# Two transformer layers with dilated, causal and compressed attention and feed-forward

A Trainium2 kernel in Tile, and a series of changes to it. Each change is traced through the code, then its result is given.

The kernel runs DEPTH = 2 layers over 256 tokens, each with an attention part and a feed-forward part. The weights in `ws` arrive through `raw` by DMA; those outside the `w1` units are split into `hi` and `lo` by ScalarE and VectorE, and are multiplied in three matmuls, as in `mm3` or `feat_major`, mostly into `acc` PSUM tiles. Attention work is written as Python generators: `tick` pops one pending weight split, advances every chain in `chains`, then every job in `active`, and admits one more job from `side`. The counters in `ready` and the `take`/`give` pair limit which jobs may proceed, while Tile adds the semaphores and hands out slots at first writes. The jobs share small tags such as `pt` (4 slots), `pT` (5), `drb` (1) and the five `att` PSUM banks.

## The inputs

The reference program's inputs, by name, type and shape:

~~~text
x: float32 [1, 256, 1024]
norm_mix_g: float32 [2, 1024]
w_in: float32 [2, 1024, 7960]
a_q_g: float32 [2, 64]
a_k_g: float32 [2, 64]
b_q_g: float32 [2, 64]
b_k_g: float32 [2, 3, 64]
cmp_pos: float32 [2, 2, 32, 64]
cmp_w1: float32 [2, 2, 2048, 256]
cmp_w2: float32 [2, 2, 256, 64]
w_proj_a: float32 [2, 512, 1024]
w_proj_b: float32 [2, 512, 1024]
w_out: float32 [2, 1024, 1024]
norm_ffn_g: float32 [2, 1024]
w_up: float32 [2, 1024, 5632]
conv_w: float32 [2, 3, 2816]
conv_b: float32 [2, 2816]
w_down: float32 [2, 2816, 1024]
~~~

## The kernel

This version passes the check below. Parts that the changes do not touch are left out, as marked.

~~~python
from collections import deque
from contextlib import ExitStack
import numpy as np
import concourse.bass as bass
import concourse.tile as tile
from concourse import mybir
from concourse._compat import with_exitstack
from concourse.masks import make_identity
F32 = mybir.dt.float32
F32R = mybir.dt.float32r
BF16 = mybir.dt.bfloat16
AF = mybir.ActivationFunctionType
ALU = mybir.AluOpType
AX = mybir.AxisListType
PSUM = bass.MemoryType.PSUM
P = 128
D = 1024
S = 256
DEPTH = 2
DFF = 2816
NFT = DFF // P
EPS = 1e-6
NEG = -1e30
TINY = 1e-30
C_GELU = 0.7978845608028654
UW = 2048
A_SEGS = [(kind, hp, g) for hp in range(4) for kind in "qkv" for g in range(3)]
MERGE_AT = (1, 2, 3, 5)
W1_AT = (5, 6, 8, 10)
ORDER = np.concatenate(
    [np.arange(32) * 4 + r for r in (0, 1, 2, 3)] + [P + np.arange(32) * 4 + r for r in (3, 2, 1, 0)])
HALF = (np.concatenate([ORDER[0:64], ORDER[192:256]]), np.concatenate([ORDER[128:192], ORDER[64:128]]))
# ... lines 33 to 52 left out
N_UNITS = len(layer_units())
FFN_AT = [u[0] for u in layer_units()].index("up")
def _unit_width(u):
    if u[0] == "in" and u[1] == "c11":
        return 4 * 280
    return UW
# ... lines 59 to 69 left out
        def tiles(w):
            k, n = w.shape
            return w.reshape(k // P, P, n).transpose(1, 0, 2).reshape(P, -1)
# ... lines 73 to 92 left out
def shape_tables():
    half = 32
    inv = (np.float32(10000.0) ** (-np.arange(half, dtype=np.float32) / np.float32(half))).astype(np.float32)
    def cs(pos):
        ang = pos.astype(np.float32)[:, None] * inv[None, :]
        c, s = np.cos(ang).astype(np.float32), np.sin(ang).astype(np.float32)
        return np.concatenate([c, c], 1), np.concatenate([-s, s], 1)
# ... lines 100 to 102 left out
    ropec = np.stack([np.tile(cc, (8, 1)), np.tile(sc, (8, 1))], 1)
    def mask(q, k, d=0):
        dist = q[:, None] - k[None, :]
        ok = dist >= 0
        if d:
            ok &= (dist % d == 0) & (dist // d <= P)
        return np.where(ok, 0.0, NEG).astype(np.float32)
    t0, t1 = ORDER[:P], ORDER[P:]
    m2 = np.concatenate(
        [mask(t0, t0, 1), mask(t1, ORDER, 1)] + [mask(h, h, d) for h in HALF for d in (4, 16)]
        + [mask(t1, ORDER)], 1)
    cv = (16 * np.arange(16)[None, :] + 31 <= ORDER[:, None]).astype(np.float32)
    cv = cv.reshape(2, P, 16).transpose(1, 0, 2)
# ... lines 116 to 119 left out
def by_residue(ap, t):
    r = ap.rearrange("p a (i r) -> p a r i", r=4)
    if t == 0:
        return r
    a = [list(z) for z in r.ap]
    off = r.offset + 3 * a[2][0]
    a[2][0] = -a[2][0]
    return bass.AP(tensor=r.tensor, offset=off, ap=a)
def swap_halves(ap):
    r = ap.rearrange("p h (u d) -> p h u d", u=2)
    a = [list(z) for z in r.ap]
    off = r.offset + a[2][0]
    a[2][0] = -a[2][0]
    return bass.AP(tensor=r.tensor, offset=off, ap=a)
@with_exitstack
def block_kernel(ctx, tc, x_in, xo_in, ws, g_norm, g_rope, pos, w2, conv, rope_c, ropec_c, mask_c, misc_c, out):
    nc = tc.nc
    V, A, G, T = nc.vector, nc.scalar, nc.gpsimd, nc.tensor
    com = ctx.enter_context(tc.tile_pool(name="com", bufs=1))
    acc_p = ctx.enter_context(tc.tile_pool(name="acc", bufs=3, space=PSUM))
    att_p = ctx.enter_context(tc.tile_pool(name="att", bufs=5, space=PSUM))
    def acc():
        t = acc_p.tile([P, 512], F32, name="acc")
        return t
    def att():
        t = att_p.tile([P, 512], F32, name="att")
        return t
    x = com.tile([P, 8, S], F32, name="x")
    warm = com.tile([P, 32], F32, name="warm")
    G.memset(warm, 0.0)
    A.activation(warm, warm, AF.Square)
    gain = com.tile([P, 2 * DEPTH, 8], F32, name="gain")
    ones = com.tile([P, P], F32, name="ones")
    G.memset(ones, 1.0)
    ident = com.tile([P, P], F32, name="ident")
    make_identity(nc, ident)
    masks = com.tile([P, 1152], F32, name="masks")
    misc = com.tile([P, 96], F32, name="misc")
    ropec = com.tile([P, 2, 64], F32, name="ropec")
    cossin = com.tile([P, 2, 2, 64], F32, name="cossin")
    cmask = misc[:, 0:32].rearrange("p (t c) -> p t c", t=2)
    cvalid = misc[:, 32:64].rearrange("p (t c) -> p t c", t=2)
    vbd = misc[:, 64:72]
    units = [(l,) + u for l in range(DEPTH) for u in layer_units()]
    split = {}
    nxt = [0]
    ui = [0]
    ffn_pool = [None]
    early = {}
    def load_half(i, c0, w):
        raw = com.tile([P, UW // 2], F32, name="raw", bufs=5)
        nc.sync.dma_start(raw[:, :w], ws[i][:, c0:c0 + w])
        return raw[:, :w]
    def ffn_turn(i):
        ffn_n = i % N_UNITS - FFN_AT
        return ffn_n % 3 == 0
    def prepare(upto):
        while nxt[0] < len(units) and nxt[0] <= upto:
            i = nxt[0]
            u = units[i][1:]
            ffn = u[0] in ("up", "down")
            if ffn and ffn_pool[0] is None:
                return
            if u[0] == "w1":
                split[i] = [load_half(i, c0, UW // 2) for c0 in (0, UW // 2)]
                nxt[0] += 1
                continue
            w = _unit_width(u)
            pool, nb = (ffn_pool[0], 1) if ffn and ffn_turn(i) else (com, 2)
            hi = pool.tile([P, UW], F32R, name="hi", bufs=nb)
            lo = pool.tile([P, UW], F32R, name="lo", bufs=nb)
            for c0 in (0, w // 2):
                if (i, c0) in early:
                    raw = early.pop((i, c0))
                else:
                    raw = load_half(i, c0, w // 2)
                c = slice(c0, c0 + w // 2)
                def halve(h=hi[:, c], l=lo[:, c], r=raw):
                    A.copy(h, r)
                    V.tensor_sub(l, r, h.bitcast(F32))
                pend.append((i, halve))
            split[i] = (hi, lo)
            nxt[0] += 1
    pend = deque()
    def flush(upto):
        while pend and pend[0][0] <= upto:
            pend.popleft()[1]()
    def next_unit(ahead=2):
        i = ui[0]
        ui[0] += 1
        flush(i)
        prepare(i + ahead - 1)
        flush(i)
        if ahead != 2 or units[i][1] in ("up", "down", "out") :
            flush(i + ahead - 1)
        return split.pop(i)
# ... lines 216 to 218 left out
    def advance(gens, g):
        try:
            next(g)
        except StopIteration:
            gens.remove(g)
    def start(g):
        chains.append(g)
        advance(chains, g)
    def tick(depth=5):
        if pend:
            pend.popleft()[1]()
        for g in list(chains):
            advance(chains, g)
        for g in list(active):
            advance(active, g)
        if side and len(active) < depth:
            active.append(side.popleft())
            advance(active, active[-1])
    def drain():
        while side or active or chains:
            tick()
    def mm3(o, a_hi, a_lo, b_hi, b_lo, first, last):
        T.matmul(o, a_hi, b_hi, start=first, stop=False)
        T.matmul(o, a_lo, b_hi, start=False, stop=False)
        T.matmul(o, a_hi, b_lo, start=False, stop=last)
    def split_evac(hi, lo, src):
        A.copy(hi, src)
        V.tensor_sub(lo, src, hi.bitcast(F32))
    sums = {}
    def new_u(pool=com, name="hT"):
        u = pool.tile([P, 2, 8, S], F32R, name=name)
        sums.clear()
        return u
    def feed(u, m, gi, permute, src=None):
        src = x if src is None else src
        xm = src[:, m]
        gc = gain[:, gi, m:m + 1]
        if not permute:
            A.activation(u[:, 0, m], xm, AF.Copy, scale=gc)
            V.scalar_tensor_tensor(u[:, 1, m], xm, gc, u[:, 0, m].bitcast(F32), op0=ALU.mult, op1=ALU.subtract)
        else:
            for t in range(2):
                tok = slice(t * P, (t + 1) * P)
                v = by_residue(src[:, m:m + 1, tok], t)[:, 0]
                hi, lo = [u[:, i, m, tok].rearrange("p (r i) -> p r i", r=4) for i in range(2)]
                A.activation(hi, v, AF.Copy, scale=gc)
                V.scalar_tensor_tensor(lo, v, gc, hi.bitcast(F32), op0=ALU.mult, op1=ALU.subtract)
        if m == 0:
            sums["acc"] = com.tile([P, S], F32, name="acc2", bufs=1)
        sq = sums["acc"] if m == 0 else com.tile([P, S], F32, name="sq", bufs=2)
        if src is not x and m < 4:
            G.tensor_tensor(sq, xm, xm, op=ALU.mult)
        else:
            A.activation(sq, xm, AF.Square)
        if m == 0:
            return
        if m < 7:
            G.tensor_add(sums["acc"], sums["acc"], sq)
            return
        fin = com.tile([P, S], F32, name="fin", bufs=1)
        if not permute:
            V.tensor_add(fin, sums["acc"], sq)
        else:
            for t in range(2):
                tok = slice(t * P, (t + 1) * P)
                V.tensor_add(fin[:, tok].rearrange("p (r i) -> p r i", r=4), by_residue(sums["acc"][:, None, tok], t)[:, 0],
                             by_residue(sq[:, None, tok], t)[:, 0])
        sums["fin"] = fin
    def rstd_col():
        ps = att()
        for t in range(2):
            T.matmul(ps[:, t:t + 1], sums["fin"][:, t * P:(t + 1) * P], ones[:, 0:1], start=True, stop=True)
        r = com.tile([P, 3, 2], F32, name="rstd", bufs=2)
        V.tensor_scalar(r[:, 0], ps[:, 0:2], 1.0 / D, EPS, op0=ALU.mult, op1=ALU.add)
        G.tensor_tensor(r[:, 1], r[:, 0], mhalf[:, 0:2], op=ALU.pow)
        V.tensor_scalar(r[:, 2], r[:, 1], 0.5, None, op0=ALU.mult)
        dg = com.tile([P, S], F32, name="dg", bufs=1)
        for t in range(2):
            V.tensor_scalar(dg[:, t * P:(t + 1) * P], ident, r[:, 1, t:t + 1], None, op0=ALU.mult)
        sums["dg"] = dg
        return r
    def rstd_row():
        ps = att()
        T.matmul(ps[:, 0:S], ones, sums["dg"], start=True, stop=True)
        rb = com.tile([P, S], F32, name="rb", bufs=1)
        A.copy(rb, ps[:, 0:S])
        return rb
    def run(mms, hooks={}):
        for i, f in enumerate(mms):
            if i in hooks:
                hooks[i]()
            f()
    def feat_major(o, hi, lo, src, ms, nk):
        todo = []
        for k in range(nk):
            todo += [(o, hi[:, k, ms], src[:, 0, k], k == 0, False), (o, hi[:, k, ms], src[:, 1, k], False, False),
                     (o, lo[:, k, ms], src[:, 0, k], False, k == nk - 1)]
        return [lambda a=a: T.matmul(a[0], a[1], a[2], start=a[3], stop=a[4]) for a in todo]
    def attention_layer(l, pool, hT):
        def rsqrt8(o, ss, n, up):
            V.tensor_scalar(ss, ss, up / 64.0, up * EPS, op0=ALU.mult, op1=ALU.add)
            G.tensor_tensor(o, ss, mhalf[:, :n], op=ALU.pow)
# ... lines 321 to 323 left out
        tabs = pool.tile([P, 2, 2, 5, 64], F32, name="tabs")
        if l == 0:
            nc.sync.dma_start(cossin, rope_c.rearrange("p (a t d) -> p a t d", a=2, t=2))
        gr = pool.tile([P, 2, 6, 64], F32, name="gr", tag="pt", bufs=4)
        nc.sync.dma_start(gr, bass.AP(tensor=g_rope.tensor, offset=g_rope.offset + l * 768, ap=[[0, P], [1, 768]])
                    .rearrange("p (a k d) -> p a k d", a=2, k=6))
        post = pool.tile([P, 2, 16], F32, name="post")
        nc.sync.dma_start(post, pos[l].rearrange("p (a j) -> p a j", a=2))
        w2t = pool.tile([P, 2, 2, 64], F32, name="w2t")
        nc.sync.dma_start(w2t, w2[l].rearrange("p (a b d) -> p a b d", a=2, b=2))
        for a in range(2):
            G.tensor_tensor(tabs[:, a], cossin[:, a, :, None, :].to_broadcast([P, 2, 5, 64]),
                            gr[:, a, None, 0:5, :].to_broadcast([P, 2, 5, 64]), op=ALU.mult)
        tabc = pool.tile([P, 2, 64], F32, name="tabc")
        G.tensor_tensor(tabc, ropec, gr[:, :, 5, :], op=ALU.mult)
        qscA = pool.tile([P, 2, 4, 3, 2], F32, name="qscA")
        qscH = pool.tile([P, 2, 4, 2, 2], F32, name="qscH")
        qscB = pool.tile([P, 2, 8], F32, name="qscB")
        qS = pool.tile([P, 2, 4, S], F32R, name="qS")
        bigF = pool.tile([P, 2, 16, 2, 16], F32, name="F", tag="bigF", bufs=1)
        def big(n, tag):
            t = pool.tile([P, 2, 4, S], F32R, name=n, tag=tag, bufs=1)
            return t
        gs = pool.tile([P, 2, 3, 8], F32, name="gs")
        kS = pool.tile([P, 2, 4, S], F32R, name="kS")
        vB = pool.tile([P, 2, 2, P], F32, name="vB")
        kraw = pool.tile([P, 2, 2, P], F32, name="kraw", tag="qraw", bufs=4)
        craw = pool.tile([P, 2, 4, 64], F32, name="craw", tag="pt", bufs=4)
        oT = {}
        qkT, vA = {}, {}
        nrm = {}
        def scaled(dst, src, t, r=slice(0, P)):
            A.activation(dst, src, AF.Copy, scale=nrm["col"][r, 1, t:t + 1])
        ready = {"b": 0, "o": 0, "t": 0, 0: 0, 1: 0, 2: 0, 3: 0}
        def rope_run(raw, kind, t, nh, ksc, fin):
            t1 = pool.tile([P, 8, 64], F32, name="t1", bufs=4)[:, :nh]
            A.activation(t1, raw, AF.Square)
            yield
            ss = pool.tile([P, 2, 8], F32, name="rss", bufs=4)
            V.tensor_reduce(ss[:, 0, :nh], t1, axis=AX.X, op=ALU.add)
            rk = ss[:, 1, :nh] if ksc is None else ksc
            rsqrt8(rk, ss[:, 0, :nh], nh, 1.0 if ksc is None else 64.0)
            yield
            for _ in range(3 if ksc is None else 0):
                yield
            if ksc is None:
                V.tensor_tensor(raw, raw, rk[:, :, None].to_broadcast([P, nh, 64]), op=ALU.mult)
            t2 = pool.tile([P, 8, 64], F32, name="t2", bufs=1)[:, :nh]
            V.tensor_tensor(t1, raw, tabs[:, 0, t, kind, None, :].to_broadcast([P, nh, 64]), op=ALU.mult)
            V.tensor_tensor(t2.rearrange("p h (u d) -> p h u d", u=2), swap_halves(raw),
                            tabs[:, 1, t, kind].rearrange("p (u d) -> p u d", u=2)[:, None].to_broadcast([P, nh, 2, 32]),
                            op=ALU.mult)
            V.tensor_add(t1, t1, t2)
            yield
            yield
            fin(t1)
        def chunk_in(c, ncols, post_fn):
            ps = [acc(), acc()]
            for kh in range(2):
                hi, lo = next_unit(1 if c == "c10" and kh == 1 else 2)
                hi = hi[:, :4 * ncols].rearrange("p (k n) -> p k n", k=4)
                lo = lo[:, :4 * ncols].rearrange("p (k n) -> p k n", k=4)
                for t in range(2):
                    for k in range(4):
                        kk = kh * 4 + k
                        tok = slice(t * P, (t + 1) * P)
                        mm3(ps[t][:, :ncols], hT[:, 0, kk, tok], hT[:, 1, kk, tok], hi[:, k], lo[:, k],
                            kh == 0 and k == 0, kh == 1 and k == 3)
                    if kh == 1:
                        if c == "c10" and t == 0:
                            nrm["col"] = rstd_col()
                        post_fn(t, ps[t])
                    tick()
                if c in range(9) and 2 * c + kh in W1_AT:
                    w1_unit(W1_AT.index(2 * c + kh))
        def post_c10(t, ps):
            scaled(craw[:, t], ps[:, 0:256].rearrange("p (a d) -> p a d", d=64), t)
            scaled(kraw[:, t, 0], ps[:, 256:384], t)
            scaled(vB[:, t, 0], ps[:, 384:512], t)
            rope_b(0, t)
        def post_c11(t, ps):
            scaled(kraw[:, t, 1], ps[:, 0:128], t)
            scaled(vB[:, t, 1], ps[:, 128:256], t)
            A.activation(gs[:, t], ps[:, 256:280].rearrange("p (a h) -> p a h", a=3), AF.Tanh,
                         scale=nrm["col"][:, 2, t:t + 1])
            V.tensor_scalar(gs[:, t], gs[:, t], 0.5, 0.5, op0=ALU.mult, op1=ALU.add)
            rope_b(1, t)
        def rope_b(b, t):
            def fin(r):
                rd = pool.tile([P, 2, 2, 64], F32, name="rd", tag="t2", bufs=1)
                V.tensor_copy(rd, r[:, 0:2, None, :].to_broadcast([P, 2, 2, 64]))
                ps = att()
                for kv in range(2):
                    T.transpose(ps[:, kv * P:(kv + 1) * P], rd[:, kv].rearrange("p a d -> p (a d)"), ident)
                tok = slice(t * P, (t + 1) * P)
                split_evac(kS[:, 0, 2 * b:2 * b + 2, tok], kS[:, 1, 2 * b:2 * b + 2, tok],
                           ps[:, :256].rearrange("p (a q) -> p a q", a=2))
                ready["b"] += 1
            start(rope_run(kraw[:, t, b].rearrange("p (h d) -> p h d", d=64), 3 + b, t, 2, None, fin))
        def post_bq(t, ps):
            raw = pool.tile([P, 8, 64], F32, name="qraw", bufs=4)
            scaled(raw, ps.rearrange("p (h d) -> p h d", d=64), t)
            def fin(r):
                p2 = att()
                for s in range(4):
                    T.transpose(p2[:, s * P:(s + 1) * P], r[:, 2 * s:2 * s + 2].rearrange("p a d -> p (a d)"), ident)
                tok = slice(t * P, (t + 1) * P)
                for a in range(2):
                    r, w = slice(64 * a, 64 * a + 64), slice(64 - 64 * a, P - 64 * a)
                    split_evac(qS[r, a, :, tok], qS[w, a, :, tok], p2[r].rearrange("p (a q) -> p a q", a=4))
                ready["b"] += 1
            start(rope_run(raw, 2, t, 8, qscB[:, t], fin))
        def post_a(c):
            segs = A_SEGS[4 * c:4 * c + 4]
            runs = []
            for i, (kind, hp, g) in enumerate(segs):
                if runs and runs[-1][0] == kind and runs[-1][1] == hp:
                    runs[-1][4] += 1
                else:
                    runs.append([kind, hp, g, i, 1])
            def post(t, ps):
                tok = slice(t * P, (t + 1) * P)
                raw = None
                for kind, hp, g, i, n in runs:
                    src = ps[:, i * P:(i + n) * P]
                    gs_ = list(range(g, g + n))
                    if kind == "v":
                        if hp not in vA:
                            vA[hp] = pool.tile([P, 2, 3, P], F32, name="vA", bufs=2)
# ... lines 453 to 461 left out
                    if (kind, hp) not in qkT:
                        qkT[kind, hp] = pool.tile([P, 3, S], F32, name="qkT", bufs=4)
                    dst = qkT[kind, hp]
                    raw = pool.tile([P, 8, 64], F32, name="qraw", bufs=4)
                    scaled(raw[:, :2 * n], src.rearrange("p (h d) -> p h d", d=64), t)
                    ksc = None if kind == "k" else qscA[:, t, hp, g:g + n].rearrange("p a b -> p (a b)")
                    def fin(r, dst=dst, g=g, n=n, kind=kind, hp=hp):
                        p2 = att()
                        for s in range(n):
                            T.transpose(p2[:, s * P:(s + 1) * P],
                                        r[:, 2 * s:2 * s + 2].rearrange("p a d -> p (a d)"), ident)
                        p2 = p2[:, :n * P].rearrange("p (a q) -> p a q", a=n)
                        if g == 0:
                            A.copy(dst[:, 0, tok], p2[:, 0])
                        if g + n > 1:
                            g1 = max(g, 1)
                            for half in range(2):
                                b = 64 * (half ^ t)
                                A.copy(dst[:, g1:g + n, half * P + b:half * P + b + 64], p2[:, g1 - g:, b:b + 64])
                                if kind == "q":
                                    G.tensor_copy(qscH[b:b + 64, half, hp, g1 - 1:g + n - 1],
                                                  qscA[b:b + 64, t, hp, g1:g + n])
                        ready[hp] += n
                    start(rope_run(raw[:, :2 * n], 0 if kind == "q" else 1, t, 2 * n, ksc, fin))
            return post
        def rev2(ap):
            a = [list(z) for z in ap.ap]
            off = ap.offset + a[-1][0]
            a[-1][0] = -a[-1][0]
            return bass.AP(tensor=ap.tensor, offset=off, ap=a)
        def col_pair(o, mms, first, last):
            for i, (out_ap, v, p) in enumerate(mms):
                for h in range(2):
                    r = slice(64 * h, 64 * h + 64)
                    T.matmul(out_ap(o[r]), v(h), p[h], start=first and i == 0, stop=last and i == len(mms) - 1)
        def transposed(pt, b0, b1):
            p2 = att()
            for i in range(b0, b1):
                T.transpose(p2[:, (i - b0) * P:(i - b0 + 1) * P], pt[:, i * P:(i + 1) * P], ident)
            n = b1 - b0
            e = pool.tile([P, 4, P], F32, name="pT", bufs=5)
            A.copy(e[:, 0:n], p2[:, :n * P].rearrange("p (a q) -> p a q", a=n))
            return e
        free = {"pt": 4, "pT": 5}
        def take(tag, n):
            while free[tag] < n:
                yield
            free[tag] -= n
        def give(tag, n):
            free[tag] += n
        def spread(drb):
            ps = att()
            for i in range(2):
                T.transpose(ps[:, i * P:(i + 1) * P], drb[:, i].rearrange("p a d -> p (a d)"), ident)
            sc = pool.tile([P, S], F32, name="sc", bufs=1)
            A.copy(sc, ps[:, 0:S])
            return sc
        def job_a(hp):
# ... lines 520 to 522 left out
            mx = pool.tile([P, 2, 7], F32, name="mx", bufs=2)
            nb = pool.tile([P, 2, 4], F32, name="nb", bufs=2)
            ds = pool.tile([P, 2, 4], F32, name="ds", bufs=2)
            dr = pool.tile([P, 2, 2], F32, name="dr", bufs=2)
# ... lines 527 to 529 left out
            pts = []
            def maxes(src, a, c, o, w, scale, m):
                V.tensor_tensor_reduce(out=pts[a][:, o:o + w], in0=src[:, c:c + w], in1=masks[:, o:o + w], scale=scale,
                                       scalar=-3e38, op0=ALU.add, op1=ALU.max, accum_out=mx[:, a, m:m + 1])
            def qk_seq():
                s0 = [att(), att()]
                for q0, k1, c0 in ((0, P, 0), (P, S, P)):
                    for a in range(2):
                        T.matmul(s0[a][:, c0:c0 + k1], qT[rows[a], 0, q0:q0 + P], kT[rows[a], 0, 0:k1],
                                 start=True, stop=True)
                return s0
            def qk_dil():
                s1 = [att(), att()]
                for half in range(2):
                    tok = slice(half * P, (half + 1) * P)
                    for g in (1, 2):
                        c0 = (2 * half + g - 1) * P
                        for a in range(2):
                            T.matmul(s1[a][:, c0:c0 + P], qT[rows[a], g, tok], kT[rows[a], g, tok],
                                     start=True, stop=True)
                return s1
            def max_seq(s0):
                for a in range(2):
                    pt = pool.tile([P, 896], F32, name="pt", bufs=4)
                    pts.append(pt)
                    maxes(s0[a], a, 0, 0, P, qscA[:, 0, hp, 0, a:a + 1], 0)
                    maxes(s0[a], a, P, P, S, qscA[:, 1, hp, 0, a:a + 1], 3)
            def max_dil(s1):
                for a in range(2):
                    for half in range(2):
                        for g in (1, 2):
                            i = 2 * half + g - 1
                            maxes(s1[a], a, i * P, 384 + i * P, P, qscH[:, half, hp, g - 1, a:a + 1], 3 * half + g)
# ... lines 563 to 580 left out
            yield
            V.tensor_tensor(dr[lo], ds[lo, :, 0:2], ds[lo, :, 2:4], op=ALU.add)
            V.tensor_tensor(dr[up], ds[up, :, 0:2], rev2(ds[up, :, 2:4]), op=ALU.add)
            V.reciprocal(dr, dr)
            drb = pool.tile([P, 2, 2, 64], F32, name="drb", bufs=1)
            V.tensor_copy(drb, dr.rearrange("p a t -> p t a")[:, :, :, None].to_broadcast([P, 2, 2, 64]))
            yield from take("pT", 2)
            e = [transposed(pts[a], 0, 4) for a in range(2)]
            yield
            sc = spread(drb)
            o = att()
            def vh(t, g):
                return lambda h: va[:, t, g, 64 * h:64 * h + 64]
            def halved(half):
                def f(z):
                    z = z[:, 0:S].rearrange("p (s c) -> p s c", c=64)
                    return z[:, 0:4:3] if half == 0 else z[:, 1:3]
                return f
            def half_p(i, half):
                v = [e[h][:, i].rearrange("p (s c) -> p s c", c=64) for h in range(2)]
                return v if half == 0 else [rev_seg(z) for z in v]
            col_pair(o, [(lambda z: z[:, 0:S], vh(0, 0), [e[h][:, 0:2].rearrange("p a q -> p (a q)") for h in range(2)]),
                         (lambda z: z[:, P:S], vh(1, 0), [e[h][:, 2] for h in range(2)]),
                         (halved(0), vh(0, 1), half_p(3, 0))], True, False)
            give("pT", 2)
            yield from take("pT", 2)
            e = [transposed(pts[a], 4, 7) for a in range(2)]
            give("pt", 2)
            yield
            col_pair(o, [(halved(0), vh(0, 2), half_p(0, 0)), (halved(1), vh(1, 1), half_p(1, 1)),
                         (halved(1), vh(1, 2), half_p(2, 1))], False, True)
            give("pT", 2)
            yield
            res = pool.tile([P, S], F32, name="res", bufs=1)
            V.tensor_tensor(res, o[:, 0:S], sc, op=ALU.mult)
            split_evac(oT["a"][:, 0, hp], oT["a"][:, 1, hp], res)
        def rev_seg(ap):
            a = [list(z) for z in ap.ap]
            off = ap.offset + a[1][0]
            a[1][0] = -a[1][0]
            return bass.AP(tensor=ap.tensor, offset=off, ap=a)
        def job_b(hp, t):
            while ready["b"] < 6:
                yield
            nk = P * (t + 1)
            tok = slice(t * P, (t + 1) * P)
            kv = hp // 2
            mx = pool.tile([P, 2, 4], F32, name="mxb", bufs=4)
            d = pool.tile([P, 2, 2, 2], F32, name="db", bufs=6)
            e = []
            def qk(a):
                s = att()
                for i in range(2):
                    T.matmul(s[:, :2 * nk].rearrange("p (b k) -> p b k", b=2), qS[:, a, hp, tok], kS[:, i, kv:4:2, 0:nk],
                             start=i == 0, stop=i == 1)
                return s
            def softmax(a, s):
                pt = pool.tile([P, 896], F32, name="pt", bufs=4)
                for b in range(2):
                    V.tensor_tensor_reduce(out=pt[:, b * nk:(b + 1) * nk], in0=s[:, b * nk:(b + 1) * nk],
                                           in1=masks[:, 896 * t:896 * t + nk],
                                           scale=qscB[:, t, 2 * hp + a:2 * hp + a + 1],
                                           scalar=-3e38, op0=ALU.add, op1=ALU.max, accum_out=mx[:, a, b:b + 1])
                V.tensor_scalar(mx[:, a, 2:4], mx[:, a, 0:2], -1.0, None, op0=ALU.mult)
                for b in range(2):
                    A.activation(pt[:, b * nk:(b + 1) * nk], pt[:, b * nk:(b + 1) * nk], AF.Exp,
                                 bias=mx[:, a, 2 + b:3 + b], accum_out=d[:, 0, b, a:a + 1])
                return pt
            yield from take("pt", 1)
            s0 = qk(0)
            yield
            p0 = softmax(0, s0)
            s1 = qk(1)
            yield
            yield from take("pT", 2)
            e.append(transposed(p0, 0, 2 * (t + 1)))
            p1 = softmax(1, s1)
            yield
            yield
            V.reciprocal(d[:, 1], d[:, 0])
            V.tensor_tensor(d[:, 1], d[:, 1], gs[:, t, 1:3, 2 * hp:2 * hp + 2], op=ALU.mult)
            drb = pool.tile([P, 2, 2, 64], F32, name="drb", bufs=1)
            V.tensor_copy(drb, d[:, 1, :, :, None].to_broadcast([P, 2, 2, 64]))
            e.append(transposed(p1, 0, 2 * (t + 1)))
            give("pt", 1)
            yield
            sc = spread(drb)
            o = att()
            for b in range(2):
                col_pair(o, [(lambda z, b=b: z[:, b * P:(b + 1) * P],
                              lambda h, b=b, kt=kt: vB[:, kt, b, kv * 64:(kv + 1) * 64],
                              [e[h][:, b * (t + 1) + kt] for h in range(2)]) for kt in range(t + 1)], True, True)
            give("pT", 2)
            yield
            ob = pool.tile([P, S], F32, name="res", bufs=1)
            V.tensor_tensor(ob, o[:, 0:S], sc, op=ALU.mult)
            V.tensor_add(ob_all()[:, hp, tok], ob[:, 0:P], ob[:, P:S])
            ready["o"] += 1
        def ob_all():
            if "ob" not in hps:
                hps["ob"] = pool.tile([P, 4, S], F32, name="ob_all")
            return hps["ob"]
        Fc = {}
        hps = {}
        pad = pool.tile([P, 16], F32, name="pad")
        G.memset(pad, 0.0)
        oT["a"] = big("oTa", "bigA")
        def job_cmp1():
            for kv in range(2):
                ps = att()
                dup = pool.tile([P, 2, 2, 2, 64], F32, name="cdup", tag="pT", bufs=5)
                for h in range(2):
                    V.tensor_copy(dup[:, h], craw[:, :, 2 * kv + h, None, :].to_broadcast([P, 2, 2, 64]))
                for h in range(2):
                    for t in range(2):
                        T.transpose(ps[:, (2 * h + t) * P:(2 * h + t + 1) * P],
                                    dup[:, h, t].rearrange("p a d -> p (a d)"), ident)
                T2 = pool.tile([P, 2, 264], F32, name="T2", tag="pt", bufs=4)
                for t in range(2):
                    src = ps.rearrange("p (h t r i) -> p h t r i", h=2, t=2, r=4)[:, :, t]
                    for u in range(2):
                        c0 = t * P + 1 - u
                        A.copy(by_residue(T2[64 * u:64 * u + 64, :, c0:c0 + P], t), src[64 * u:64 * u + 64])
                if kv == 0:
                    hps["F"] = bigF
                Fv = hps["F"][:, kv]
                G.memset(Fv[:, :, :, 15:16], 0.0)
                for h in range(2):
                    tv = T2[:, h, 1:1 + S].rearrange("p (c j u) -> p u j c", j=8, u=2)
                    for jh in range(2):
                        V.tensor_tensor(Fv[:, 8 * jh:8 * jh + 8, h, 0:15], tv[:, 0, :, jh:15 + jh],
                                        post[:, kv, 8 * jh:8 * jh + 8, None].to_broadcast([P, 8, 15]), op=ALU.add)
                Fc[kv] = Fv
                yield
        def w1_unit(w):
            while len(Fc) < 2:
                tick()
            if w == 0:
                hps["ps"] = att()
            ps = hps["ps"]
            for jp, half in enumerate(next_unit()):
                wv = half.rearrange("p (u v n) -> p u v n", u=2, v=2)
                for kv in range(2):
                    for u in range(2):
                        r = 64 * kv + 32 * u
                        jj = 4 * w + 2 * jp + u
                        T.matmul(ps[r:r + 32, 0:256], hps["F"][:, kv, jj].rearrange("p h c -> p (h c)"), wv[:, u, kv],
                                 start=jj < 2, stop=jj >= 14)
            if w < 3:
                return
            hid = pool.tile([P, 256], F32, name="hid", bufs=1)
# ... lines 732 to 734 left out
        def job_cmp2():
# ... lines 736 to 741 left out
            gl = pool.tile([P, 4, P], F32, name="gl", tag="pT", bufs=5)
# ... lines 743 to 752 left out
            hr = pool.tile([P, 4, P], F32, name="hr", tag="pT", bufs=5)
# ... lines 754 to 758 left out
            cs = pool.tile([P, 4, P], F32, name="cs", tag="vA", bufs=2)
# ... lines 760 to 765 left out
            ss = pool.tile([P, 2], F32, name="css")
# ... lines 767 to 778 left out
            kf = pool.tile([P, 2, P], F32R, name="kf", tag="hid", bufs=1)
            split_evac(kf[:, 0], kf[:, 1], ps[:, :P])
            vcb = pool.tile([P, 8, 64], F32, name="vcb", tag="vA", bufs=2)
# ... lines 782 to 791 left out
            es = pool.tile([P, 16, 16], F32, name="es", tag="pt", bufs=4)
# ... lines 793 to 797 left out
            sm = pool.tile([P, 3, 16], F32, name="sm")
# ... lines 799 to 814 left out
            eT = pool.tile([P, S], F32, name="eT", tag="hid", bufs=1)
# ... lines 816 to 868 left out
        for ab in "ba":
# ... lines 870 to 872 left out
            for u in range(2):
# ... lines 874 to 880 left out
                if ab == "a" and u == 0:
                    mT = com.tile([P, 2, 8, S], F32R, name="hT")
# ... lines 883 to 914 left out
    def ffn_up(l, pool, u, act):
        cw = pool.tile([P, NFT, 4], F32, name="cw")
        nc.sync.dma_start(cw, conv[l].rearrange("p (f i) -> p f i", i=4))
        box = {}
        def unit(hooks, first=False):
            hi, lo = [z.rearrange("p (k n) -> p k n", k=8) for z in next_unit(3)]
            p1 = acc()
            outs = [p1[:, 0:S], att()[:, 0:S] if first else p1[:, S:]]
            lists = [feat_major(outs[mt], hi, lo, u, slice(mt * P, (mt + 1) * P), 8) for mt in range(2)]
            if first:
                mms = [f for i in range(0, 24, 3) for ls in lists for f in ls[i:i + 3]]
            else:
                mms = lists[0] + lists[1]
            run(mms, hooks)
            return outs if first else [p1]
        def post_g(c, p1):
            z = pool.tile([P, 2, S], F32, name="z", bufs=3)
            g = pool.tile([P, 2, S], F32, name="g", bufs=2)
# ... lines 933 to 947 left out
        def second(c, pg):
            return {10: lambda: post_g(c, pg)}
# ... lines 950 to 980 left out
    with tc.tile_pool(name="start", bufs=1, reuse_waits="tile") as pool:
        xo = pool.tile([P, 8, S], F32, name="xo")
# ... lines 983 to 986 left out
        mhalf = com.tile([P, 16], F32, name="mhalf")
# ... lines 988 to 993 left out
        for m in range(8):
            if m in (1, 3):
                if m == 1:
                    prepare(0)
                pend.popleft()[1]()
            feed(hT, m, 0, False, xo)
    for l in range(DEPTH):
        with tc.tile_pool(name=f"attn{l}", bufs=1, reuse_waits="tile") as pool:
            mT = attention_layer(l, pool, hT)
        with tc.tile_pool(name=f"ffn{l}", bufs=1, reuse_waits="tile") as pool:
            ffn_pool[0] = pool
            u = new_u(pool, "u")
            act = pool.tile([P, 2, NFT, S], F32R, name="act")
            pad = pool.tile([P, 16], F32, name="pad")
            G.memset(pad, 0.0)
            hT = out_proj(l, u, mT)
            ffn_up(l, pool, hT, act)
            hT = ffn_down(l, act)
            ffn_pool[0] = None
def kernel(**inp):
    import concourse.bacc as _bacc
    from concourse.bass_utils import run_bass_kernel_spmd as _run
    inp = {k: np.asarray(v) for k, v in inp.items()}
    f = np.float32
# ... lines 1018 to 1028 left out
    host = [("x", xt), ("xo", xo), ("ws", pack_stream(inp)), ("g_norm", g_norm), ("g_rope", g_rope), ("pos", pos),
            ("w2", w2), ("conv", conv), ("rope", rope), ("ropec", ropec), ("mask", mask), ("misc", misc)]
    nc = _bacc.Bacc("TRN2", target_bir_lowering=False, num_devices=1, dynamic_dma_scratch_size=1024)
    arrays, args = {}, []
    for name, a in host:
        a = np.ascontiguousarray(a)
        arrays[f"in_{name}_dram"] = a
        args.append(nc.dram_tensor(f"in_{name}_dram", a.shape, mybir.dt.from_np(a.dtype), kind="ExternalInput").ap())
    args.append(nc.dram_tensor("out_0_dram", (D, S), F32, kind="ExternalOutput").ap())
    with tile.TileContext(nc) as tc:
        block_kernel(tc, *args)
    r = _run(nc, [arrays], core_ids=[0])
    return np.ascontiguousarray(r.results[0]["out_0_dram"].T)[None]
~~~

## The check

Each version is built for the chip and then run in the instruction-level simulator with its race detector on. The run must end, and the outputs must be finite and agree with the reference within bounds. A version can fail by a data race (a PSUM bank conflict among them), a semaphore race, a deadlock, NaN or inf, wrong values, a read of memory that it has not written, or a refusal by the build. The simulator fills memory that was never written with NaN and refuses most reads of bytes that still belong to an earlier tile. Tile gives a tile its slot at its first write; tiles of one tag take their slots in the order in which the code first writes them, while other ready work may be reordered; a deadlock over slots is found when the kernel is built.

## Change 1, to the kernel above

~~~diff
--- before.py
+++ after.py
@@ -1035,7 +1035,7 @@
         arrays[f"in_{name}_dram"] = a
         args.append(nc.dram_tensor(f"in_{name}_dram", a.shape, mybir.dt.from_np(a.dtype), kind="ExternalInput").ap())
     args.append(nc.dram_tensor("out_0_dram", (D, S), F32, kind="ExternalOutput").ap())
-    with tile.TileContext(nc) as tc:
+    with tile.TileContext(nc, linearize=True) as tc:
         block_kernel(tc, *args)
     r = _run(nc, [arrays], core_ids=[0])
     return np.ascontiguousarray(r.results[0]["out_0_dram"].T)[None]
~~~

The change passes linearize=True to the TileContext, so that instructions are kept in the order in which the code prints them, and alters nothing else. Two things are to be checked: whether each drb, which has one buffer, is read by its spread before another job_a or job_b first writes its own, and whether the five att slots cover every att tile still awaiting a read in printed order.

`job_b` writes `drb` with one `V.tensor_copy`, transposes `p1`, yields, and only on its next turn calls `spread(drb)`, whose two `T.transpose` are the tile's readers. `ready["b"]` reaches 6 through four `rope_b` and two `post_bq` chains, which `tick` advances before `active`, so every `job_b` waiting at `while ready["b"] < 6` leaves in one tick. `free["pT"]` is 5, so two of them pass `yield from take("pT", 2)` in the same tick, and two yields later both reach `drb` in one tick.

Printed order is then first copy, second copy, first `spread`. With `bufs=1` the second copy waits for the slot, the slot waits for the first job's transposes, and `linearize=True` keeps those transposes behind the second copy. The circle is closed.

In `att`, `softmax(0, s0)` is printed before `s1 = qk(1)`, so four jobs hold at most four score tiles, and `transposed` borrows the fifth until its `A.copy`. At the second copy both jobs have read theirs, so `att` is outside the circle. The build deadlocks over `drb`.

Verdict: it deadlocks.

Result: the version deadlocked.

~~~text
DeadlockException: Deadlock detected!
Tile drb_858 (needed by I-859, InstTensorCopy from kernel.py::663) is waiting for a slot of tag 'drb' (without tag= or offset=, a tile's tag is its name) of pool 'attn0' (bufs=1); all of that tag's slots are held by drb_849.
If the tiles on a line above must be live at the same time, raise bufs= for their tag or give some of them another tag.
  line 1038, in kernel: with tile.TileContext(nc, linearize=True) as tc:
~~~

## Change 2, to the kernel above

~~~diff
--- before.py
+++ after.py
@@ -646,35 +646,34 @@
                     A.activation(pt[:, b * nk:(b + 1) * nk], pt[:, b * nk:(b + 1) * nk], AF.Exp,
                                  bias=mx[:, a, 2 + b:3 + b], accum_out=d[:, 0, b, a:a + 1])
                 return pt
+            def normalize(a, pt):
+                V.reciprocal(d[:, 1, :, a], d[:, 0, :, a])
+                V.tensor_tensor(d[:, 1, :, a], d[:, 1, :, a], gs[:, t, 1:3, 2 * hp + a], op=ALU.mult)
+                for b in range(2):
+                    V.tensor_scalar(pt[:, b * nk:(b + 1) * nk], pt[:, b * nk:(b + 1) * nk], d[:, 1, b, a:a + 1], None,
+                                    op0=ALU.mult)
             yield from take("pt", 1)
             s0 = qk(0)
             yield
             p0 = softmax(0, s0)
             s1 = qk(1)
             yield
+            normalize(0, p0)
+            p1 = softmax(1, s1)
+            yield
             yield from take("pT", 2)
             e.append(transposed(p0, 0, 2 * (t + 1)))
-            p1 = softmax(1, s1)
-            yield
-            yield
-            V.reciprocal(d[:, 1], d[:, 0])
-            V.tensor_tensor(d[:, 1], d[:, 1], gs[:, t, 1:3, 2 * hp:2 * hp + 2], op=ALU.mult)
-            drb = pool.tile([P, 2, 2, 64], F32, name="drb", bufs=1)
-            V.tensor_copy(drb, d[:, 1, :, :, None].to_broadcast([P, 2, 2, 64]))
+            normalize(1, p1)
+            yield
             e.append(transposed(p1, 0, 2 * (t + 1)))
             give("pt", 1)
             yield
-            sc = spread(drb)
             o = att()
-            for b in range(2):
-                col_pair(o, [(lambda z, b=b: z[:, b * P:(b + 1) * P],
-                              lambda h, b=b, kt=kt: vB[:, kt, b, kv * 64:(kv + 1) * 64],
-                              [e[h][:, b * (t + 1) + kt] for h in range(2)]) for kt in range(t + 1)], True, True)
+            col_pair(o, [(lambda z: z[:, 0:P], lambda h, b=b, kt=kt: vB[:, kt, b, kv * 64:(kv + 1) * 64],
+                          [e[h][:, b * (t + 1) + kt] for h in range(2)]) for b in range(2) for kt in range(t + 1)], True, True)
             give("pT", 2)
             yield
-            ob = pool.tile([P, S], F32, name="res", bufs=1)
-            V.tensor_tensor(ob, o[:, 0:S], sc, op=ALU.mult)
-            V.tensor_add(ob_all()[:, hp, tok], ob[:, 0:P], ob[:, P:S])
+            V.tensor_copy(ob_all()[:, hp, tok], o[:, 0:P])
             ready["o"] += 1
         def ob_all():
             if "ob" not in hps:
@@ -687,10 +686,11 @@
         oT["a"] = big("oTa", "bigA")
         def job_cmp1():
             for kv in range(2):
-                ps = att()
                 dup = pool.tile([P, 2, 2, 2, 64], F32, name="cdup", tag="pT", bufs=5)
                 for h in range(2):
                     V.tensor_copy(dup[:, h], craw[:, :, 2 * kv + h, None, :].to_broadcast([P, 2, 2, 64]))
+                yield
+                ps = att()
                 for h in range(2):
                     for t in range(2):
                         T.transpose(ps[:, (2 * h + t) * P:(2 * h + t + 1) * P],
@@ -1035,7 +1035,7 @@
         arrays[f"in_{name}_dram"] = a
         args.append(nc.dram_tensor(f"in_{name}_dram", a.shape, mybir.dt.from_np(a.dtype), kind="ExternalInput").ap())
     args.append(nc.dram_tensor("out_0_dram", (D, S), F32, kind="ExternalOutput").ap())
-    with tile.TileContext(nc) as tc:
+    with tile.TileContext(nc, linearize=True) as tc:
         block_kernel(tc, *args)
     r = _run(nc, [arrays], core_ids=[0])
     return np.ascontiguousarray(r.results[0]["out_0_dram"].T)[None]
~~~

The change scales job_b's probabilities before their transposes, sums both branches in one PSUM group, adds a yield in job_cmp1 and sets linearize=True. Two things are to be checked: whether take("pt", 1) covers the pt tiles that job_b keeps live from softmax to transposed, and whether every other slot, drb and cdup included, is released in printed order before the next first write needs it.

`take("pt", 1)` charges one of the four units in `free["pt"]`, and `give("pt", 1)` returns it after both transposes. The changed job writes `p0`, normalizes it, and then prints `p1 = softmax(1, s1)`. Only after a yield and `take("pT", 2)` does `transposed(p0, ...)` read `p0`. Each job therefore keeps two `pt` tiles live against one unit, and four admitted jobs ask for eight slots of `bufs=4`.

Jobs waiting at `while ready["b"] < 6` leave in one tick and move in step. Three are enough. In one tick their `p0` tiles take three slots. In the next, the first job's `p1` takes the fourth and the second job's `p1` finds none. Its first `V.tensor_tensor_reduce` waits for a slot, every slot waits for transposes printed in a later tick, and `linearize=True` holds those behind the waiting write.

`job_b` no longer writes `drb`. A `cdup` kept over the new yield is one `pT` slot beside the four of two admitted jobs, which makes five. Neither enters the circle, and the build deadlocks over `pt`.

Verdict: it deadlocks.

Result: the version deadlocked.

~~~text
DeadlockException: Deadlock detected!
Tile pt_757 (needed by I-758, InstCustomDveAnt from kernel.py::640) is waiting for a slot of tag 'pt' (without tag= or offset=, a tile's tag is its name) of pool 'attn0' (bufs=4); all of that tag's slots are held by pt_685, pt_694, pt_703, pt_747.
If the tiles on a line above must be live at the same time, raise bufs= for their tag or give some of them another tag.
  line 1038, in kernel: with tile.TileContext(nc, linearize=True) as tc:
~~~

## Change 3, to the kernel above

~~~diff
--- before.py
+++ after.py
@@ -622,6 +622,7 @@
         def job_b(hp, t):
             while ready["b"] < 6:
                 yield
+            yield
             nk = P * (t + 1)
             tok = slice(t * P, (t + 1) * P)
             kv = hp // 2
@@ -646,35 +647,34 @@
                     A.activation(pt[:, b * nk:(b + 1) * nk], pt[:, b * nk:(b + 1) * nk], AF.Exp,
                                  bias=mx[:, a, 2 + b:3 + b], accum_out=d[:, 0, b, a:a + 1])
                 return pt
+            def normalize(a, pt):
+                V.reciprocal(d[:, 1, :, a], d[:, 0, :, a])
+                V.tensor_tensor(d[:, 1, :, a], d[:, 1, :, a], gs[:, t, 1:3, 2 * hp + a], op=ALU.mult)
+                for b in range(2):
+                    V.tensor_scalar(pt[:, b * nk:(b + 1) * nk], pt[:, b * nk:(b + 1) * nk], d[:, 1, b, a:a + 1], None,
+                                    op0=ALU.mult)
             yield from take("pt", 1)
             s0 = qk(0)
             yield
             p0 = softmax(0, s0)
             s1 = qk(1)
             yield
+            normalize(0, p0)
+            p1 = softmax(1, s1)
+            yield
             yield from take("pT", 2)
             e.append(transposed(p0, 0, 2 * (t + 1)))
-            p1 = softmax(1, s1)
-            yield
-            yield
-            V.reciprocal(d[:, 1], d[:, 0])
-            V.tensor_tensor(d[:, 1], d[:, 1], gs[:, t, 1:3, 2 * hp:2 * hp + 2], op=ALU.mult)
-            drb = pool.tile([P, 2, 2, 64], F32, name="drb", bufs=1)
-            V.tensor_copy(drb, d[:, 1, :, :, None].to_broadcast([P, 2, 2, 64]))
+            normalize(1, p1)
+            yield
             e.append(transposed(p1, 0, 2 * (t + 1)))
             give("pt", 1)
             yield
-            sc = spread(drb)
             o = att()
-            for b in range(2):
-                col_pair(o, [(lambda z, b=b: z[:, b * P:(b + 1) * P],
-                              lambda h, b=b, kt=kt: vB[:, kt, b, kv * 64:(kv + 1) * 64],
-                              [e[h][:, b * (t + 1) + kt] for h in range(2)]) for kt in range(t + 1)], True, True)
+            col_pair(o, [(lambda z: z[:, 0:P], lambda h, b=b, kt=kt: vB[:, kt, b, kv * 64:(kv + 1) * 64],
+                          [e[h][:, b * (t + 1) + kt] for h in range(2)]) for b in range(2) for kt in range(t + 1)], True, True)
             give("pT", 2)
             yield
-            ob = pool.tile([P, S], F32, name="res", bufs=1)
-            V.tensor_tensor(ob, o[:, 0:S], sc, op=ALU.mult)
-            V.tensor_add(ob_all()[:, hp, tok], ob[:, 0:P], ob[:, P:S])
+            V.tensor_copy(ob_all()[:, hp, tok], o[:, 0:P])
             ready["o"] += 1
         def ob_all():
             if "ob" not in hps:
~~~

The change scales job_b's probabilities before their transposes, sums both branches in one PSUM group, and adds a yield after the ready["b"] wait. Two things are to be checked: whether the o group starts once per head half and adds every b and kt term, and whether p1 can always get a pt slot under take("pt", 1) with p0 not yet transposed.

`col_pair` sets `start=first and i == 0` for each `h`, and its list now has 2(t + 1) entries, with `b` and `kt` bound as lambda defaults. The two starts write partitions 0–63 and 64–127. The Trainium skill's PSUM page says a start clears only the quadrants its matmul writes, so neither clears the other. Block `b * (t + 1) + kt` is key tile `kt` of branch `b`. Each query row was already scaled by its gate over its sum in `normalize`, so `o` holds both branches added, and one `V.tensor_copy` moves it out.

If four jobs in step fill the four `pt` slots with `p0`, the first `p1` write waits. Nothing in `transposed(p0, ...)` reads `p1`: it needs the normalized `p0`, a `pT` slot and an `att` slot. `take("pT", 2)` admits two jobs, four tiles of five. The four unread `s1` tiles leave a fifth `att` slot for `p2`.

The instructions are not held to printed order, so these transposes are ready work that goes ahead of the waiting write. They release the first two `p0` tiles, whose slots the first two `p1` writes take; the other two `p1` tiles take the slots that these give back after their own transposes.

Verdict: it passes the check.

Result: the version passed the check.

## Change 4, to the kernel above

~~~diff
--- before.py
+++ after.py
@@ -355,7 +355,7 @@
         def scaled(dst, src, t, r=slice(0, P)):
             A.activation(dst, src, AF.Copy, scale=nrm["col"][r, 1, t:t + 1])
         ready = {"b": 0, "o": 0, "t": 0, 0: 0, 1: 0, 2: 0, 3: 0}
-        def rope_run(raw, kind, t, nh, ksc, fin):
+        def rope_run(raw, kind, t, nh, ksc, fin, pre=None):
             t1 = pool.tile([P, 8, 64], F32, name="t1", bufs=4)[:, :nh]
             A.activation(t1, raw, AF.Square)
             yield
@@ -374,24 +374,48 @@
                             tabs[:, 1, t, kind].rearrange("p (u d) -> p u d", u=2)[:, None].to_broadcast([P, nh, 2, 32]),
                             op=ALU.mult)
             V.tensor_add(t1, t1, t2)
+            if pre:
+                pre(t1)
             yield
             yield
             fin(t1)
         def chunk_in(c, ncols, post_fn):
             ps = [acc(), acc()]
+            un = {}
+            def unit(kh):
+                un[kh] = [z[:, :4 * ncols].rearrange("p (k n) -> p k n", k=4)
+                          for z in next_unit(1 if c == "c10" and kh == 1 else 2)]
+            def mms(kh, t, ks, first, last):
+                for k in ks:
+                    tok = slice(t * P, (t + 1) * P)
+                    mm3(ps[t][:, :ncols], hT[:, 0, kh * 4 + k, tok], hT[:, 1, kh * 4 + k, tok], un[kh][0][:, k],
+                        un[kh][1][:, k], first and k == ks[0], last and k == ks[-1])
+            if c == "c11":
+                unit(0)
+                for t in range(2):
+                    for kh in range(2):
+                        if t == 0 and kh == 1:
+                            unit(1)
+                        mms(kh, t, range(4), kh == 0, kh == 1)
+                        if kh == 1:
+                            post_fn(t, ps[t])
+                        tick()
+                return
             for kh in range(2):
-                hi, lo = next_unit(1 if c == "c10" and kh == 1 else 2)
-                hi = hi[:, :4 * ncols].rearrange("p (k n) -> p k n", k=4)
-                lo = lo[:, :4 * ncols].rearrange("p (k n) -> p k n", k=4)
+                unit(kh)
+                if c == "c10" and kh == 0:
+                    for k in range(4):
+                        for t in range(2):
+                            mms(0, t, [k], k == 0, False)
+                        if k % 2:
+                            tick()
+                    continue
                 for t in range(2):
-                    for k in range(4):
-                        kk = kh * 4 + k
-                        tok = slice(t * P, (t + 1) * P)
-                        mm3(ps[t][:, :ncols], hT[:, 0, kk, tok], hT[:, 1, kk, tok], hi[:, k], lo[:, k],
-                            kh == 0 and k == 0, kh == 1 and k == 3)
-                    if kh == 1:
-                        if c == "c10" and t == 0:
+                    mms(kh, t, range(4), kh == 0, kh == 1)
+                    if kh == 1 and (c != "c10" or t == 1):
+                        if c == "c10":
                             nrm["col"] = rstd_col()
+                            post_fn(0, ps[0])
                         post_fn(t, ps[t])
                     tick()
                 if c in range(9) and 2 * c + kh in W1_AT:
~~~

The change restructures chunk_in: c10 interleaves both token halves per k and posts both after rstd_col, c11 finishes one token half before the other, and rope_run gains an unused pre argument. Two things are to be checked: whether each ps[t] accumulation starts and stops exactly once, and whether c11's first hi and lo stay valid, without blocking the prefetch, until the second token half has read them.

`mm3` starts on its first matmul and stops on its third; `mms` passes `first and k == ks[0]` and `last and k == ks[-1]`. In `c10` the first unit calls `mms(0, t, [k], k == 0, False)`, which starts each `ps[t]` once, at k = 0. The second unit uses `range(4)` with `last` true, which stops it at k = 3. The two interleaved groups are separate `acc` tiles of 512 fp32, one bank each. In `c11` each `t` runs `kh` 0 with a start, then `kh` 1 with a stop. Both `c10` posts follow `rstd_col()`, so `nrm["col"]` is set.

The `com` tags `hi` and `lo` have two slots, filled by `c11`'s two units. `unit(1)` prepares the following unit, whose `raw` loads use the separate five-slot tag and go on. If it takes a third `hi`, the `halve` popped by `tick` is printed before token half 1 reads `un[0]`.

That `A.copy` gets its slot only after those reads. The matmuls need `hT`, `un[0]` and an `acc` slot freed by `post_c10`, none of which depends on the copy, so they proceed and release it. `pre` stays `None`.

Verdict: it passes the check.

Result: the version passed the check.

## Change 5, to the kernel above

~~~diff
--- before.py
+++ after.py
@@ -147,12 +147,15 @@
     x = com.tile([P, 8, S], F32, name="x")
     warm = com.tile([P, 32], F32, name="warm")
     G.memset(warm, 0.0)
-    A.activation(warm, warm, AF.Square)
     gain = com.tile([P, 2 * DEPTH, 8], F32, name="gain")
     ones = com.tile([P, P], F32, name="ones")
     G.memset(ones, 1.0)
     ident = com.tile([P, P], F32, name="ident")
+    idle = att()
+    for i in range(14):
+        T.matmul(idle[:, 0:P], ones, ones, start=True, stop=True)
     make_identity(nc, ident)
+    perm = com.tile([P, 2, P], F32, name="perm")
     masks = com.tile([P, 1152], F32, name="masks")
     misc = com.tile([P, 96], F32, name="misc")
     ropec = com.tile([P, 2, 64], F32, name="ropec")
@@ -188,12 +191,13 @@
             pool, nb = (ffn_pool[0], 1) if ffn and ffn_turn(i) else (com, 2)
             hi = pool.tile([P, UW], F32R, name="hi", bufs=nb)
             lo = pool.tile([P, UW], F32R, name="lo", bufs=nb)
-            for c0 in (0, w // 2):
+            step = w // 4 if (i, w // 4) in early else w // 2
+            for c0 in range(0, w, step):
                 if (i, c0) in early:
                     raw = early.pop((i, c0))
                 else:
-                    raw = load_half(i, c0, w // 2)
-                c = slice(c0, c0 + w // 2)
+                    raw = load_half(i, c0, step)
+                c = slice(c0, c0 + step)
                 def halve(h=hi[:, c], l=lo[:, c], r=raw):
                     A.copy(h, r)
                     V.tensor_sub(l, r, h.bitcast(F32))
@@ -263,6 +267,17 @@
                 hi, lo = [u[:, i, m, tok].rearrange("p (r i) -> p r i", r=4) for i in range(2)]
                 A.activation(hi, v, AF.Copy, scale=gc)
                 V.scalar_tensor_tensor(lo, v, gc, hi.bitcast(F32), op0=ALU.mult, op1=ALU.subtract)
+        if src is not x:
+            if m % 2:
+                sq = com.tile([P, 2, S], F32, name="sq2", bufs=2)
+                A.activation(sq, src[:, m - 1:m + 1], AF.Square)
+                if m > 1:
+                    V.tensor_add(sq, sq, sums["acc"])
+                sums["acc"] = sq
+            if m == 7:
+                sums["fin"] = com.tile([P, S], F32, name="fin", bufs=1)
+                V.tensor_add(sums["fin"], sq[:, 0], sq[:, 1])
+            return
         if m == 0:
             sums["acc"] = com.tile([P, S], F32, name="acc2", bufs=1)
         sq = sums["acc"] if m == 0 else com.tile([P, S], F32, name="sq", bufs=2)
@@ -1035,7 +1050,7 @@
         arrays[f"in_{name}_dram"] = a
         args.append(nc.dram_tensor(f"in_{name}_dram", a.shape, mybir.dt.from_np(a.dtype), kind="ExternalInput").ap())
     args.append(nc.dram_tensor("out_0_dram", (D, S), F32, kind="ExternalOutput").ap())
-    with tile.TileContext(nc) as tc:
+    with tile.TileContext(nc, linearize=True) as tc:
         block_kernel(tc, *args)
     r = _run(nc, [arrays], core_ids=[0])
     return np.ascontiguousarray(r.results[0]["out_0_dram"].T)[None]
~~~

The change adds idle matmuls, drops the warm activation, allocates perm, allows quarter-width early loads, squares xo in pairs in feed, and sets linearize=True. Two things are to be checked: whether sums["fin"] receives all eight squared slices through sq2 and sums["acc"], and whether in printed order each single-buffered drb is read by spread before another job_a or job_b writes the next.

With `src` equal to `xo`, `feed` squares slices `m - 1` and `m` at each odd `m`, adds the previous `sums["acc"]` from m = 3 on, and stores the pair back. After m = 7, `sq[:, 0]` holds slices 0, 2, 4, 6 and `sq[:, 1]` holds 1, 3, 5, 7; their sum goes into `fin`. Only the new and the previous `sq2` are live, which matches `bufs=2`. All eight slices arrive.

`job_b` copies into `drb`, yields, and calls `spread(drb)` one turn later. Jobs held at `while ready["b"] < 6` are released in the same tick. With `free["pT"]` at 5, two of them take 2 each together, and after the same two yields both print their `drb` copy in one tick, before either `spread`.

The second copy needs the single slot. The slot is returned by the two transposes in the first job's `spread`. `linearize=True` places those transposes after the second copy, which cannot go. Each step waits for the next, so the build deadlocks over `drb`.

Verdict: it deadlocks.

Result: the version deadlocked.

~~~text
DeadlockException: Deadlock detected!
Tile drb_862 (needed by I-863, InstTensorCopy from kernel.py::678) is waiting for a slot of tag 'drb' (without tag= or offset=, a tile's tag is its name) of pool 'attn0' (bufs=1); all of that tag's slots are held by drb_853.
If the tiles on a line above must be live at the same time, raise bufs= for their tag or give some of them another tag.
  line 1053, in kernel: with tile.TileContext(nc, linearize=True) as tc:
~~~
